# A change to a kernel

A Trainium2 kernel in Tile. Each change is traced through the code before it is run; then its result is given, and at the end why.

## The inputs

From the reference program:

~~~python
D_MODEL = 1024
BATCH = 1
SEQ = 1024
DEPTH = 1
N_MIXERS = 3
RMS_EPS = 1e-6
BLOCK = 128
NEG = -1e30
SWA_HEAD_DIM = 64
SWA_HEADS = D_MODEL // SWA_HEAD_DIM
SWA_KV_HEADS = SWA_HEADS // 8
SWA_GROUP = SWA_HEADS // SWA_KV_HEADS
WINDOW = 128
SB_HEAD_DIM = 64
SB_HEADS = D_MODEL // SB_HEAD_DIM
RET_QK_DIM = 256
RET_HEADS = D_MODEL // RET_QK_DIM
RET_V_DIM = 2 * RET_QK_DIM
D_FF = 4 * D_MODEL
N_A = len(range(0, DEPTH, N_MIXERS))
N_B = len(range(1, DEPTH, N_MIXERS))
N_C = len(range(2, DEPTH, N_MIXERS))
kernel_name = "hybrid_swa_stickbreak_retnet_trunk"
_drawn_inputs = setup_inputs
def setup_inputs(seed: int = 0) -> dict:
    key = jax.random.key(seed)
    ks = jax.random.split(key, 16)
    def dense(k, shape):
        return jax.random.normal(k, shape, jnp.float32) * (shape[-2] ** -0.5)
    def gain(k, shape):
        return 1.0 + 0.02 * jax.random.normal(k, shape, jnp.float32)
    swa_qkv_dim = (SWA_HEADS + 2 * SWA_KV_HEADS) * SWA_HEAD_DIM
    ret_in_dim = 2 * RET_HEADS * RET_QK_DIM + 2 * RET_HEADS * RET_V_DIM
    return {
        "x": jax.random.normal(ks[0], (BATCH, SEQ, D_MODEL), jnp.float32),
        "attn_norm": gain(ks[1], (DEPTH, D_MODEL)),
        "mlp_norm": gain(ks[2], (DEPTH, D_MODEL)),
        "final_norm": gain(ks[3], (D_MODEL,)),
        "swa_w_qkv": dense(ks[4], (N_A, D_MODEL, swa_qkv_dim)),
        "swa_sinks": 0.5 * jax.random.normal(ks[5], (N_A, SWA_HEADS), jnp.float32),
        "swa_w_o": dense(ks[6], (N_A, SWA_HEADS * SWA_HEAD_DIM, D_MODEL)),
        "sb_w_qkv": dense(ks[7], (N_B, D_MODEL, 3 * SB_HEADS * SB_HEAD_DIM)),
        "sb_w_o": dense(ks[8], (N_B, SB_HEADS * SB_HEAD_DIM, D_MODEL)),
        "ret_w_in": dense(ks[9], (N_C, D_MODEL, ret_in_dim)),
        "ret_w_o": dense(ks[10], (N_C, RET_HEADS * RET_V_DIM, D_MODEL)),
        "mlp_w_up": dense(ks[11], (DEPTH, D_MODEL, D_FF)),
        "mlp_w_down": dense(ks[12], (DEPTH, D_FF, D_MODEL)),
    }
def setup_inputs(seed=0):
    import zlib
    import numpy as np
    out = dict(_drawn_inputs(seed))
    spreads = {}
    factors = {'attn_norm': 5.903, 'mlp_norm': 8.462, 'final_norm': 26.979, 'swa_sinks': 82.082}
    for name, (base, spread) in spreads.items():
        noise = np.random.default_rng([zlib.crc32(name.encode()), seed]).standard_normal(out[name].shape)
        drawn = base * np.exp(spread * noise) if base else spread * noise
        out[name] = __import__('jax').numpy.asarray(drawn.astype(out[name].dtype))
    for name, factor in factors.items():
        out[name] = (out[name] * factor).astype(out[name].dtype)
    return out
~~~

## The kernel

This version passes the check below. Parts that the changes do not touch are left out, as marked.

~~~python
import numpy as np
import concourse.bass as bass
import concourse.tile as tile
from concourse import mybir
F32 = mybir.dt.float32
F32R = mybir.dt.float32r
I32 = mybir.dt.int32
AF = mybir.ActivationFunctionType
ALU = mybir.AluOpType
AX = mybir.AxisListType
PSUM = bass.MemoryType.PSUM
P = 128
T = 1024
DM = 1024
KT = DM // P
H = 16
HD = 64
NB = T // P
DFF = 4096
NG = DFF // (2 * P)
EPS = 1e-6
WARM = 9
Q0 = 4
RATE = 5.05
SCALE = HD ** -0.5
class Ordered:
    def __init__(self, tc, engine):
        self.tc, self.engine, self.ordered, self.prev = tc, engine, False, None
    def __getattr__(self, name):
        method = getattr(self.engine, name)
        def emit(*args, **kw):
            ins = method(*args, **kw)
            if self.ordered and self.prev is not None:
                self.tc.add_manual_dep(
                    ins.ins, self.prev,
                    mybir.DependencyInfo(mybir.DependencyClass.NoSync, mybir.DependencyReason.DATA), reason="order")
            self.prev = ins.ins.name if self.ordered else None
            return ins
        return emit
class Item:
    def __init__(self, first, second):
        self.steps = [first, second] if first else [second]
    def run(self):
        while self.steps:
            self.steps.pop(0)()
def trunk(tc, xT, gains, wqkv, wo, wup, wdn, bias_d, sinks_d, ident_d, mask_d, outT):
    nc = tc.nc
    v, s, g, pe = (Ordered(tc, e) for e in (nc.vector, nc.scalar, nc.gpsimd, nc.tensor))
    const = tc.alloc_tile_pool(name="const", bufs=1)
    big = tc.alloc_tile_pool(name="big", bufs=1)
    pmm = tc.alloc_tile_pool(name="pmm", bufs=2, space=PSUM)
    def atile(dt, name):
        return big.tile([P, 1024], dt, tag="A", name=name, bufs=16)
    def qtile(dt, name):
        return big.tile([P, 1024], dt, tag="Q", name=name, bufs=8)
    def otile(dt, name):
        return big.tile([P, 1024], dt, tag="O", name=name, bufs=6)
    def wtile(dt, name):
        return big.tile([P, 1024], dt, tag="W", name=name, bufs=6)
    def rtile(name):
        return big.tile([P, 1024], F32, tag="R", name=name, bufs=3)
    def mmtile(name):
        return pmm.tile([P, 512], F32, tag="mm", name=name)
    ident = const.tile([P, P], F32, name="ident")
    ones = const.tile([P, P], F32, name="ones")
    mask = const.tile([P, P], I32, name="mask")
    gn = const.tile([P, 3, KT], F32, name="gn")
    sinks = const.tile([P, KT, 4], F32, name="sinks")
    rq = const.tile([P, NB], F32, name="rq")
    eps = const.tile([P, 1], F32, name="eps")
    v.memset(ones, 1.0)
    v.memset(eps, EPS)
    tiny = []
    def mm(out, lhsT, rhs, start, stop, **kw):
        pe.matmul(out, lhsT=lhsT, rhs=rhs, start=start, stop=stop, **kw)
        if tiny:
            tiny.pop(0)()
    def tr(out, in_):
        pe.transpose(out, in_, ident)
    def wsplit(raw, hi, lo, sl):
        s.copy(hi[:, sl], raw[:, sl])
        v.tensor_tensor(lo[:, sl], raw[:, sl], hi[:, sl].bitcast(F32), op=ALU.subtract)
    def wload(src, alloc, name):
        raw = rtile(f"{name}_r")
        nc.sync.dma_start(raw, src)
        hi = alloc(F32R, f"{name}_h")
        lo = alloc(F32R, f"{name}_l")
        wsplit(raw, hi, lo, slice(0, 1024))
        return hi, lo
    def mm3(ps, w, x, sl, first, last):
        wh, wl = w
        xh, xl = x
        mm(ps, wh, xh[:, sl], first, False)
        mm(ps, wh, xl[:, sl], False, False)
        mm(ps, wl, xh[:, sl], False, last)
    def wsl(w, i):
        return w[0][:, i * P:(i + 1) * P], w[1][:, i * P:(i + 1) * P]
    def colsum(ps, sq, n, first, last):
        for b in range(n):
            mm(ps[:, b:b + 1], sq[:, b * P:(b + 1) * P], ones[:, 0:1], first and b == 0, last and b == n - 1,
               skip_group_check=True)
    def rstd(ps, n, name):
        st = const.tile([P, 4, NB], F32, tag="st", name=f"{name}_st", bufs=3)
        var, y0, b_, y = (st[:, i, 0:n] for i in range(4))
        s.activation(y, ps[:, 0:n], AF.Sqrt, bias=eps, scale=1.0 / DM)
        v.tensor_scalar(var, ps[:, 0:n], 1.0 / DM, EPS, op0=ALU.mult, op1=ALU.add)
        v.reciprocal(y0, y)
        v.tensor_tensor(b_, y0, y0, op=ALU.mult)
        v.scalar_tensor_tensor(b_, b_, -0.5, var, op0=ALU.mult, op1=ALU.mult)
        v.scalar_tensor_tensor(y, b_, 1.5, y0, op0=ALU.add, op1=ALU.mult)
        return y
    def diag(rn, b0, n, dg):
        v.tensor_tensor(dg[:, 0:n * P].rearrange("p (b c) -> p b c", b=n), ident.unsqueeze(1).to_broadcast([P, n, P]),
                        rn[:, b0:b0 + n].unsqueeze(2).to_broadcast([P, n, P]), op=ALU.mult)
    def bcast(n, ps, dg):
        mm(ps[:, 0:n * P], ones, dg[:, 0:n * P], True, True)
    att = tc.alloc_tile_pool(name="att", bufs=1)
    patt = tc.alloc_tile_pool(name="patt", bufs=1, space=PSUM)
    pe.ordered = True
    s.activation(rq, ones[:, 0:NB], AF.Square)
    warm = patt.tile([P, 512], F32, tag="pt", name="warm")
    for i in range(WARM):
        mm(warm[:, 0:P], ones, ones, True, True)
    def small(tag, name):
        return patt.tile([P, 512], F32, tag=tag, name=name)
    xg = []
    psk = patt.tile([P, 4, 256], F32, tag="S", name="psk", bufs=2)
    psv = patt.tile([P, 4, 256], F32, tag="S", name="psv", bufs=2)
    psk = psk.rearrange("p a b -> p (a b)")
    psv = psv.rearrange("p a b -> p (a b)")
    ssq, rbc = otile(F32, "ssq"), otile(F32, "rbc")
    HALVES = (slice(0, 512), slice(512, 1024))
    wkv = [(rtile(f"{n}_r"), wtile(F32R, f"{n}_h"), wtile(F32R, f"{n}_l")) for n in ("wk", "wv")]
    def kvpart(i, sl):
        raw, hi, lo = wkv[i]
        nc.sync.dma_start(raw[:, sl], wqkv[8 + i][:, sl])
        wsplit(raw, hi, lo, sl)
    xr = [qtile(F32, f"xr{k}") for k in range(KT)]
    sqs = {0: ssq}
    def squares(k):
        if k:
            sqs[k] = big.tile([P, 1024], F32, tag="PP", name=f"sq{k}", bufs=4)
        s.activation(sqs[k], xr[k], AF.Square)
        if 0 < k < 5:
            g.tensor_tensor(ssq, ssq, sqs[k], op=ALU.add)
        if k > 5:
            v.tensor_tensor(sqs[5], sqs[5], sqs[k], op=ALU.add)
        if k == KT - 1:
            v.tensor_tensor(ssq, ssq, sqs[5], op=ALU.add)
    n1_ps = small("pt", "n1_ps")
    rn = None
    for k in range(KT):
        xh = atile(F32R, f"xh{k}")
        xl = atile(F32R, f"xl{k}")
        for sl in HALVES if k == 0 else (slice(0, 1024),):
            nc.sync.dma_start(xr[k][:, sl], xT[:, k, sl])
            if k == 0 and sl.start == 0:
                nc.sync.dma_start(gn, gains)
                kvpart(0, slice(0, 256))
            s.activation(xh[:, sl], xr[k][:, sl], AF.Copy, scale=gn[:, 0, k:k + 1])
            v.scalar_tensor_tensor(xl[:, sl], xr[k][:, sl], gn[:, 0, k:k + 1], xh[:, sl].bitcast(F32),
                                   op0=ALU.mult, op1=ALU.subtract)
        for ka, sl in ((1, slice(256, 512)), (2, slice(512, 1024))):
            if k == ka:
# ... lines 165 to 168 left out
        if k == 3:
            nc.sync.dma_start(ident, ident_d)
            nc.sync.dma_start(mask, mask_d)
            nc.sync.dma_start(sinks, sinks_d)
        if k > 1:
            squares(k - 2)
        xg.append((xh, xl))
        if k == KT - 1:
            squares(k - 1)
            squares(k)
        for ps, w in ((psk, wkv[0]), (psv, wkv[1])):
            for sl in HALVES:
                mm3(ps[:, sl], wsl(w[1:], k), xg[k], sl, k == 0, k == KT - 1)
            if k == KT - 1 and rn is None:
                colsum(n1_ps, ssq, NB, True, True)
                rn = rstd(n1_ps, NB, "n1")
    qst, o_t, live, wts = {}, {}, {}, {}
    VV, KH, KL, h = [], [], [], []
    evq, prq, later = [], [], []
    mask_b = mask.unsqueeze(1).to_broadcast([P, 4, P])
    jobs = [("q", m) for m in range(KT)] + [("o", mp) for mp in range(4)]
    def item(queue, first, second):
        it = Item(first, second)
        queue.append(it)
        return it
    def misc(n, any_=True):
        while later:
            it = later.pop(0)
            if it.steps:
                it.steps.pop(0)()
        while n and (evq or (any_ and prq)):
            it = (evq or prq).pop(0)
            if it.steps:
                it.steps.pop(0)()
                later.append(it)
                n -= 1
    def flush(items):
        for it in items:
            it.run()
    def prepare(j):
        if j >= len(jobs) or j in wts:
            return
        kind, m = jobs[j]
        raw = rtile(f"w{j}_r")
        nc.sync.dma_start(raw, wqkv[m] if kind == "q" else wo[0, m])
        hi, lo = wtile(F32R, f"w{j}_h"), wtile(F32R, f"w{j}_l")
        wts[j] = (hi, lo, [item(
            prq, lambda sl=sl: s.copy(hi[:, sl], raw[:, sl]),
            lambda sl=sl: v.tensor_tensor(lo[:, sl], raw[:, sl], hi[:, sl].bitcast(F32), op=ALU.subtract))
            for sl in HALVES])
# ... lines 219 to 252 left out
                    def hi_part(ps=ps, sl=sl, a=a, b=b):
                        s.copy(a[0:64, sl], ps[0:64])
                        s.copy(b[64:128, sl], ps[64:128])
                    def lo_part(ps=ps, sl=sl, a=a, b=b):
                        v.tensor_tensor(a[64:128, sl], ps[0:64], a[0:64, sl].bitcast(F32), op=ALU.subtract)
                        v.tensor_tensor(b[0:64, sl], ps[64:128], b[64:128, sl].bitcast(F32), op=ALU.subtract)
# ... lines 259 to 266 left out
    def fill(n):
        for _ in range(n):
            if next(filler, 0) == 0:
                return False
        return True
    def u_sinks(u):
        pr, b = divmod(u, 4)
        if b == 0:
            bias = att.tile([P, 2, P], F32, tag="bias", name=f"bias{pr}", bufs=2)
            nc.sync.dma_start(bias, bias_d[pr])
            live["bias", pr] = bias
        t = att.tile([P, 4, P + 1], F32, tag="t", name=f"t{u}", bufs=4)
        sm = att.tile([P, 3, 4], F32, tag="sm", name=f"sm{u}", bufs=4)
        live["t", u], live["sm", u] = t, sm
        g.tensor_copy(t[:, :, P:P + 1], sinks[:, pr].unsqueeze(2))
        if b == 0:
            g.memset(t[:, 0:2, 0:P], -1e30)
    def u_scores(u):
        pr, b = divmod(u, 4)
        kg = pr // 4
        S = patt.tile([P, 4, 256], F32, tag="S", name=f"S{u}", bufs=2)
# ... lines 288 to 298 left out
    def u_take(u):
        b = u % 4
        S, tm = live["S", u], live["t", u][:, :, 0:P]
        if b:
            s.copy(tm, S[:, :, 0:P])
            v.copy_predicated(tm, mask_b, S[:, :, P:2 * P])
        else:
            s.copy(tm[:, 2:4], S[:, 2:4, 0:P])
            v.copy_predicated(tm[:, 0:2], mask_b[:, 0:2], S[:, 0:2, 0:P])
            v.copy_predicated(tm[:, 2:4], mask_b[:, 2:4], S[:, 2:4, P:2 * P])
    def u_bias(u):
        pr, b = divmod(u, 4)
        tm = live["t", u][:, :, 0:P]
        for bl in range(2):
            n = 2 * b + bl
            v.scalar_tensor_tensor(tm[:, 2 * bl:2 * bl + 2], tm[:, 2 * bl:2 * bl + 2], rq[:, n:n + 1],
                                   live["bias", pr], op0=ALU.mult, op1=ALU.add)
    def u_max(u):
        v.tensor_reduce(live["sm", u][:, 0], live["t", u], axis=AX.X, op=ALU.max, negate=True)
    def u_exp(u, slots):
        t, sm = live["t", u], live["sm", u]
        for i in slots:
            s.activation(t[:, i], t[:, i], AF.Exp, bias=sm[:, 0, i:i + 1], accum_out=sm[:, 1, i:i + 1])
    def u_norm(u):
        tm, sm = live["t", u][:, :, 0:P], live["sm", u]
        v.reciprocal(sm[:, 2], sm[:, 1])
        g.tensor_tensor(tm, tm, sm[:, 2].unsqueeze(2).to_broadcast([P, 4, P]), op=ALU.mult)
    def u_transpose(u):
        t = live["t", u]
        pt = patt.tile([P, 512], F32, tag="pt", name=f"pt{u}")
        for i in range(4):
            tr(pt[:, i * P:(i + 1) * P], t[:, i, 0:P])
        live["pt", u] = pt
    def u_split(u):
        pt = live["pt", u]
        hl = att.tile([P, 2, 512], F32R, tag="hl", name=f"hl{u}", bufs=2)
        live["hl", u] = hl
        s.copy(hl[:, 0], pt)
        v.tensor_tensor(hl[:, 1], pt, hl[:, 0].bitcast(F32), op=ALU.subtract)
    def u_masks(u):
        hl = live["hl", u]
        cp = []
        for nm_, co, op_ in (("cur", 1, ALU.is_ge), ("prv", -1, ALU.is_gt)):
            m_ = big.tile([P, 1024], F32R, tag="PP", name=f"{nm_}{u}", bufs=4).rearrange("p (a c) -> p a c", a=2)
            g.affine_select(out=m_.rearrange("p a (h q) -> p (a h) q", h=4),
                            in_=hl.bitcast(F32).rearrange("p a (h q) -> p (a h) q", h=4),
                            pattern=[[0, 8], [co, P]], compare_op=op_, fill=0.0,
                            base=0, channel_multiplier=-co)
            cp.append(m_)
        live["cp", u] = cp
    def u_values(u):
# ... lines 350 to 352 left out
        pv = patt.tile([P, 2, 2, P], F32, tag="pv", name=f"pv{u}")
# ... lines 354 to 363 left out
    def u_low(u):
        pv = live["pv", u]
        c = att.tile([P, 256], F32, tag="c", name=f"c{u}", bufs=2).rearrange("p (a q) -> p a q", a=2)
        live["c", u] = c
        s.copy(c[0:64], pv[64:128, :, 0])
        s.copy(c[64:128], pv[0:64, :, 1])
    def u_sum(u):
        pv, c = live["pv", u], live["c", u]
        for hd in range(2):
            rows = slice(hd * 64, hd * 64 + 64)
            v.tensor_tensor(c[rows], pv[rows, :, hd], c[rows], op=ALU.add)
    def u_high(u):
        pr, b = divmod(u, 4)
        if b == 0:
            alloc = otile if pr < 3 else ktile if pr == 3 else wtile if pr == 4 else atile
            o_t[pr] = (alloc(F32R, f"oh{pr}"), alloc(F32R, f"ol{pr}"))
        s.copy(o_t[pr][0][:, b * 256:b * 256 + 256], live["c", u].rearrange("p a q -> p (a q)"))
    def u_rest(u):
        pr, b = divmod(u, 4)
        hi, lo = (x[:, b * 256:b * 256 + 256] for x in o_t[pr])
        v.tensor_tensor(lo, live["c", u].rearrange("p a q -> p (a q)"), hi.bitcast(F32), op=ALU.subtract)
    def ktile(dt, name):
        return big.tile([P, 1024], dt, tag="K", name=name, bufs=4)
# ... lines 387 to 390 left out
    for hf in range(2):
        diag(rn, hf * 4, 4, dg1[hf])
    v.tensor_scalar(rq, rn, SCALE, None, op0=ALU.mult)
# ... lines 394 to 396 left out
    for hf in range(2):
        ps = small(("pv", "pt")[hf], f"n1_{hf}")
# ... lines 399 to 401 left out
    def kprep(kg, queue):
        kh = big.tile([P, 1024], F32R, tag="K", name=f"kh{kg}", bufs=4)
        kl = big.tile([P, 1024], F32R, tag="K", name=f"kl{kg}", bufs=4)
        src = slice(kg * 64, kg * 64 + 64)
        oth = slice(64 - kg * 64, 128 - kg * 64)
        def one(sl):
            s.copy(kh[src, sl], kf[src, sl])
            s.copy(kh[oth, sl], kh[src, sl].bitcast(F32))
        def two(sl):
            v.tensor_tensor(kl[src, sl], kf[src, sl], kh[src, sl].bitcast(F32), op=ALU.subtract)
            v.tensor_copy(kl[oth, sl], kl[src, sl].bitcast(F32))
# ... lines 413 to 415 left out
    def vprep(n):
        ps = small(("pt", "pv")[n % 2], f"vt{n}")
        tr(ps[:, 0:P], vT[:, n * P:(n + 1) * P])
        vv = att.tile([P, 2, 2, 64], F32R, name=f"vv{n}")
        pv_ = ps[:, 0:P].rearrange("p (g d) -> p g d", g=2)
        s.activation(vv[:, :, 0], pv_, AF.Copy, scale=rn[:, n:n + 1])
        v.scalar_tensor_tensor(vv[:, :, 1], pv_, rn[:, n:n + 1], vv[:, :, 0].bitcast(F32),
                               op0=ALU.mult, op1=ALU.subtract)
        VV.append(vv)
# ... lines 425 to 430 left out
    NU = 4 * KT
# ... lines 432 to 443 left out
        on = lambda u: 0 <= u < NU
# ... lines 445 to 488 left out
    mlp = tc.alloc_tile_pool(name="mlp", bufs=1)
    dram = tc.alloc_tile_pool(name="dram", bufs=1, space=bass.MemoryType.DRAM)
    pml = tc.alloc_tile_pool(name="pml", bufs=1, space=PSUM)
    BANKS = {"X": 3, "Z": 1, "Y": 2}
    def bank(tag, name):
        if tag == "mm":
            return mmtile(name)
        return pml.tile([P, 512], F32, tag=tag, name=name, bufs=BANKS[tag])
    def pptile(dt, name):
        return big.tile([P, 1024], dt, tag="PP", name=name, bufs=4)
    def two(tile_):
        return tile_.rearrange("p (a c) -> p a c", a=2)
    def temp(name):
        return mlp.tile([P, 2, 512], F32, tag="t4", name=name, bufs=6)
    def sqtile(name):
        return mlp.tile([P, 512], F32, tag="sq", name=name, bufs=4)
    def split1(src, alloc, name):
        t = two(alloc(F32R, name))
        s.copy(t[:, 0], src)
        v.tensor_tensor(t[:, 1], src, t[:, 0].bitcast(F32), op=ALU.subtract)
        return t[:, 0], t[:, 1]
    def split2(src, alloc, name):
        hi, lo = two(alloc(F32R, f"{name}_h")), two(alloc(F32R, f"{name}_l"))
        s.copy(hi, src)
        v.tensor_tensor(lo, src, hi.bitcast(F32), op=ALU.subtract)
        return [(hi[:, i], lo[:, i]) for i in range(2)]
    def mm3b(ps, w, x, c, first, last):
        (wh, wl), (xh, xl) = w, x
        c = slice(c * P, c * P + P)
        mm(ps, wh[:, c], xh, first, False, skip_group_check=True)
        mm(ps, wh[:, c], xl, False, False, skip_group_check=True)
        mm(ps, wl[:, c], xh, False, last, skip_group_check=True)
    hd = [dram.tile([P, T], F32, name=f"hd{m}") for m in range(KT)]
    hid = [[dram.tile([P, 2, 512], F32, name=f"hid{i}_{gg}") for gg in range(NG // 2)] for i in range(7)]
    stat = {}
    def stat_part(hf, i, n=3):
        if i == 0:
            stat["ps", hf] = bank("Y", f"n2s{hf}")
        ps, sq = stat["ps", hf], stat["sq", hf][i]
        for b in range(4):
            tiny.append(lambda b=b: pe.matmul(
                ps[:, b:b + 1], lhsT=sq[:, b * P:(b + 1) * P], rhs=ones[:, 0:1], start=i == 0 and b == 0,
                stop=i == n - 1 and b == 3, skip_group_check=True))
    def stat_sum(hf):
        while tiny:
            tiny.pop(0)()
        rn2 = rstd(stat["ps", hf], 4, f"n2_{hf}")
        dg = sqtile(f"dg2_{hf}")
        diag(rn2, 0, 4, dg)
        stat["dg", hf] = dg
    def stat_bcast(hf):
        ps = bank("Y", f"n2b{hf}")
        bcast(4, ps, stat.pop(("dg", hf)))
        return ps
    def square(m, hf):
        sl = HALVES[hf]
        sq = sqtile(f"sq2_{m}_{hf}")
        s.activation(sq, h[m][:, sl], AF.Square)
        parts = stat.setdefault(("sq", hf), [])
        if m in (0, 6, 7):
            parts.append(sq)
        else:
            g.tensor_tensor(parts[0], parts[0], sq, op=ALU.add)
    x1, x2, XP = [], [], {}
    def scaled(out, i, hf, rb):
        for e in range(2):
            m = 2 * i + e
            ins = v.scalar_tensor_tensor(out[:, e], h[m][:, HALVES[hf]], gn[:, 1, m:m + 1], rb,
                                         op0=ALU.mult, op1=ALU.mult)
        return ins
    def his(src, alloc, name):
        hi, lo = two(alloc(F32R, f"{name}_h")), two(alloc(F32R, f"{name}_l"))
        s.copy(hi, src)
        def los():
            v.tensor_tensor(lo, src, hi.bitcast(F32), op=ALU.subtract)
            return [(hi[:, i], lo[:, i]) for i in range(2)]
        return los
    def first_half(i, rb):
        xt = temp(f"x1_{i}")
        scaled(xt, i, 0, rb)
        x1.append(xt)
        return his(xt, qtile, f"xb{i}")
    def stored(i, hf):
        for m in (2 * i, 2 * i + 1):
            nc.sync.dma_start(hd[m][:, HALVES[hf]], h[m][:, HALVES[hf]])
    def second_half(i, rb):
        for m in (2 * i, 2 * i + 1):
            hm = h[m][:, HALVES[1]]
            v.scalar_tensor_tensor(hm, hm, gn[:, 1, m:m + 1], rb, op0=ALU.mult, op1=ALU.mult)
    def t_sums(i):
        ta = (temp if i < 2 else lambda n: two(atile(F32, n)))(f"ta{i}")
        v.tensor_tensor(ta[:, 1], h[2 * i][:, HALVES[1]], x1[i][:, 0], op=ALU.subtract)
        v.tensor_tensor(ta[:, 0], h[2 * i + 1][:, HALVES[1]], ta[:, 1], op=ALU.subtract)
        return ta
    def t3_sum(i):
        v.tensor_tensor(x1[i][:, 0], TA[i][:, 0], x1[i][:, 0], op=ALU.subtract)
    def t4_sum(i):
        v.tensor_tensor(x1[i][:, 1], x1[i][:, 1], TA[i][:, 0], op=ALU.subtract)
    def b22_split(i):
        XP["b22", i] = split1(h[2 * i + 1][:, HALVES[1]], atile if i else ktile, f"xc{i}")
    def ring(tags):
        n = [0]
        def alloc(dt, name):
            n[0] += 1
            return tags[(n[0] - 1) % len(tags)](dt, name)
        return alloc
    def ring_up():
        W, O = [wtile], [otile]
        return ring(W * 2 + O * 2 + [ktile, atile] + W * 4 + O * 2)
    WU = {}
    def up_first(p, alloc):
        raw = two(rtile(f"wu{p}a"))
        nc.sync.dma_start(raw, wup[p, 0])
        WU["a11", p], WU["a12", p] = split2(raw, alloc, f"wa{p}")
        return raw
    SUM = {}
    def up_sums(p, raw, alloc):
        if raw is None:
            raw = two(rtile(f"wu{p}c"))
            nc.sync.dma_start(raw, wup[p, 0])
        rw = two(rtile(f"wu{p}b"))
        nc.sync.dma_start(rw, wup[p, 1])
        sa, sb = alloc(f"sa{p}"), alloc(f"sb{p}")
        g.tensor_tensor(sb[:, 0], raw[:, 0], rw[:, 0], op=ALU.subtract)
        g.tensor_tensor(sa[:, 0], rw[:, 1], sb[:, 0], op=ALU.subtract)
        g.tensor_tensor(sa[:, 1], rw[:, 0], rw[:, 1], op=ALU.add)
        g.tensor_tensor(sb[:, 1], raw[:, 1], sa[:, 0], op=ALU.subtract)
        SUM[p] = rw, sa, sb
    def up_splits(p):
        rw, sa, sb = SUM.pop(p)
        WU["s2", p], WU["s1", p] = split2(sa, walloc, f"ws{p}")
        WU["a22", p] = split1(rw[:, 1], walloc, f"wb{p}")
        WU["s3", p], WU["s4", p] = split2(sb, walloc, f"wt{p}")
    def up_load(p):
        raw, rw = two(rtile(f"wu{p}c")), two(rtile(f"wu{p}b"))
        nc.sync.dma_start(raw, wup[p, 0])
        nc.sync.dma_start(rw, wup[p, 1])
        return raw, rw
    def up_sums_inplace(p, raw, rw):
        s2 = sqtile(f"s2_{p}")
        g.tensor_tensor(raw[:, 0], raw[:, 0], rw[:, 0], op=ALU.subtract)
        g.tensor_tensor(s2, rw[:, 1], raw[:, 0], op=ALU.subtract)
        g.tensor_tensor(rw[:, 0], rw[:, 0], rw[:, 1], op=ALU.add)
        g.tensor_tensor(raw[:, 1], raw[:, 1], s2, op=ALU.subtract)
        return s2
    PS, OUT = {}, {}
    TERM = {1: ("a11", "b11"), 2: ("a12", "b21"), 3: ("s4", "b22"), 4: ("a22", "t4"),
            5: ("s1", "t1"), 6: ("s2", "t2"), 7: ("s3", "t3")}
    def relu2(out, a):
        v.scalar_tensor_tensor(out, a, 0.0, a, op0=ALU.max, op1=ALU.mult)
    def up_mms(n, p, hooks={}):
        wn, xn = TERM[n]
        key = {1: "X", 6: "X", 7: "X", 4: "X", 2: "Z", 5: "Y", 3: "Y"}[n]
        first, last = n in (1, 2, 5), n in (4, 2, 3)
        if first:
            PS[key, p] = bank("mm" if n == 1 and p == 3 else key, f"u{key}{p}")
        for i in range(4):
            mm3b(PS[key, p], WU[wn, p], XP[xn, i], i, first and i == 0, last and i == 3)
            if i in hooks:
                hooks[i]()
    def store(n, p, ap):
        nc.sync.dma_start(hid[n - 1][p // 2][:, p % 2], ap)
    def c11_add(p):
        c11 = OUT["a", p][:, 0]
        v.tensor_tensor(c11, PS["Z", p], c11, op=ALU.add)
    def snapshot(n, p):
        if n == 1:
            OUT["a", p] = two(pptile(F32, f"oa{p}"))
        else:
            OUT["b", p] = temp(f"ob{p}")
        s.copy(OUT["a" if n == 1 else "b", p][:, 0], PS["X", p])
    def c11_relu(p):
        c11 = OUT["a", p][:, 0]
        s.activation(c11, c11, AF.Relu)
        s.activation(c11, c11, AF.Square)
        store(2, p, c11)
    def up_evac(n, p):
        ps = PS["Y" if n == 3 else "X", p]
# ... lines 667 to 686 left out
        elif n == 4:
# ... lines 688 to 691 left out
            store(4, p, d4)
            g.tensor_tensor(c21, c21, c22, op=ALU.add)
            store(7, p, c21)
        elif n == 3:
            c12, d6 = OUT["b", p][:, 0], OUT["b", p][:, 1]
            v.tensor_tensor(c12, ps, c12, op=ALU.add)
            relu2(c12, c12)
            v.tensor_tensor(d6, c11, c12, op=ALU.add)
            store(6, p, d6)
            g.tensor_tensor(c12, c12, c22, op=ALU.subtract)
            store(3, p, c12)
    def up_product(n, p):
        up_mms(n, p)
        if n != 5:
            up_evac(n, p)
    def ealloc(dt, name):
        return otile(dt, name)
    woa = [wtile] * 4 + [pptile] * 4
    def wo_load(mp):
        return wload(wo[1, mp], lambda dt, n: woa.pop(0)(dt, n), f"wo1_{mp}")
    ws = [wo_load(mp) for mp in range(4)]
    for p in range(3):
        up_first(p, ealloc)
    for p in range(2):
        up_sums(p, None, lambda name: two(ktile(F32, name)))
    obanks = ["mm", "X", "mm", "X", "X"]
    TA, LO = {}, {}
    def oblock(m, hf):
        ps = bank(obanks[(hf * KT + m) % 5], f"o1_{m}_{hf}")
        for kk in range(4):
            mm3(ps, wsl(ws[m // 2], (m % 2) * 4 + kk), o_t[4 + kk], HALVES[hf], kk == 0, kk == 3)
        return ps
    def oadd(m, hf, ps):
        v.tensor_tensor(h[m][:, HALVES[hf]], ps, h[m][:, HALVES[hf]], op=ALU.add)
        square(m, hf)
    for m in range(KT):
        oadd(m, 0, oblock(m, 0))
    for e in (v, s, g):
        e.ordered = True
    rb = None
    for m in range(KT):
        if m == 0:
            for i in range(3):
                stat_part(0, i)
        if m == 7:
            stat_part(1, 0)
        ps = oblock(m, 1)
        if m == 1:
            rb = stat_bcast(0)
        if 2 <= m < 5:
            LO[m - 1] = first_half(m - 1, rb)
        if 2 <= m < 6:
            XP["b11", m - 2], XP["b21", m - 2] = LO[m - 2]()
        if m == 6:
            WU["s2", 0], WU["s1", 0] = LO["ws0"]()
        oadd(m, 1, ps)
        if m == 0:
            stat_sum(0)
            for i in range(4):
                stored(i, 0)
            wu3 = two(rtile("wu3a"))
            nc.sync.dma_start(wu3, wup[3, 0])
        if m == 1:
            LO[0] = first_half(0, rb)
        if m in (3, 4):
            WU["a22", m - 3] = split1(SUM[m - 3][0][:, 1], wtile, f"wb{m - 3}")
        if m == 4:
            u2 = up_load(2)
        if m == 5:
            LO["ws0"] = his(SUM[0][1], wtile, "ws0")
        if m % 2 == 1:
            stored(m // 2, 1)
    s2_2 = up_sums_inplace(2, *u2)
    stat_part(1, 1)
    stat_part(1, 2)
    LO["wt0"] = his(SUM[0][2], wtile, "wt0")
    WU["s3", 0], WU["s4", 0] = LO["wt0"]()
    up_mms(1, 0)
    stat_sum(1)
    LO["wa3"] = his(wu3, ktile, "wa3")
    snapshot(1, 0)
    WU["a11", 3], WU["a12", 3] = LO["wa3"]()
    bc = []
    up_mms(2, 0, {2: lambda: bc.append(stat_bcast(1))})
    rb = bc[0]
    second_half(0, rb)
    LO["ws1"] = None
    for p in range(4):
        if p < 3:
            c11_add(p)
        TA[p] = t_sums(p)
        LO[p] = his(TA[p], atile, f"xt{p}")
        if p == 3:
            t3_sum(0)
            XP["t2", p], XP["t1", p] = LO[p]()
            t4_sum(0)
            break
        up_mms(1, p + 1)
        snapshot(1, p + 1)
        if p == 1:
            LO["ws1"] = his(SUM[1][1], otile, "ws1")
        second_half(p + 1, rb)
        XP["t2", p], XP["t1", p] = LO[p]()
        up_mms(2, p + 1)
    def t34(i, alloc):
        LO["xu", i] = his(x1[i], alloc, f"xu{i}")
    def t34_lo(i):
        XP["t3", i], XP["t4", i] = LO["xu", i]()
    t34(0, atile)
    up_mms(6, 0)
    WU["s2", 1], WU["s1", 1] = LO["ws1"]()
    t3_sum(1)
    t4_sum(1)
    snapshot(6, 0)
    t34(1, ktile)
    t34_lo(0)
    up_mms(5, 0)
    t3_sum(2)
    t4_sum(2)
    walloc = ring_up()
    s2h, s1h = walloc(F32R, "ws2_h"), walloc(F32R, "ws2_l")
    s2h, s1h = two(s2h), two(s1h)
    s.copy(s2h[:, 0], s2_2)
    s.copy(s1h[:, 0], u2[1][:, 0])
    t34_lo(1)
    up_mms(6, 1)
    snapshot(6, 1)
    t3_sum(3)
    t4_sum(3)
    t34(2, atile)
    t34(3, otile)
    v.tensor_tensor(s2h[:, 1], s2_2, s2h[:, 0].bitcast(F32), op=ALU.subtract)
    v.tensor_tensor(s1h[:, 1], u2[1][:, 0], s1h[:, 0].bitcast(F32), op=ALU.subtract)
    WU["s2", 2], WU["s1", 2] = (s2h[:, 0], s2h[:, 1]), (s1h[:, 0], s1h[:, 1])
    t34_lo(2)
    up_mms(5, 1)
    t34_lo(3)
    c11_relu(0)
    up_product(6, 2)
    LO["wt1"] = his(SUM[1][2], otile, "wt1")
    WU["a22", 2] = split1(u2[1][:, 1], walloc, "wb2")
    WU["s3", 1], WU["s4", 1] = LO["wt1"]()
    c11_add(3)
    u3 = up_load(3)
    for i in range(3):
        b22_split(i)
    def c22_sum(p):
        c22 = OUT["a", p][:, 1]
        OUT["d", p] = temp(f"od{p}")
        s.copy(c22, PS["X", p])
        v.tensor_tensor(c22, PS["Y", p], c22, op=ALU.add)
        relu2(c22, c22)
        store(5, p, c22)
    def d1_sum(p):
        c11, c22 = OUT["a", p][:, 0], OUT["a", p][:, 1]
        v.tensor_tensor(OUT["d", p][:, 0], c11, c22, op=ALU.add)
        store(1, p, OUT["d", p][:, 0])
    up_mms(7, 0)
    c22_sum(0)
    b22_split(3)
    c11_relu(1)
    LO["wt2"] = his(u2[0], walloc, "wt2")
    d1_sum(0)
    up_mms(7, 1)
    c22_sum(1)
    WU["s3", 2], WU["s4", 2] = LO["wt2"]()
    s2_3 = up_sums_inplace(3, *u3)
    d1_sum(1)
    up_product(4, 0)
    up_product(3, 0)
    c11_relu(2)
    up_product(4, 1)
    up_mms(5, 2)
    up_product(3, 1)
    c11_relu(3)
    WU["s2", 3] = split1(s2_3, walloc, "ws3a")
    WU["s1", 3] = split1(u3[1][:, 0], walloc, "ws3b")
    WU["a22", 3] = split1(u3[1][:, 1], walloc, "wb3")
    up_product(7, 2)
    WU["s3", 3], WU["s4", 3] = split2(u3[0], walloc, "wt3")
    up_product(6, 3)
    up_product(4, 2)
    EARLY = 4
    raw4 = up_first(EARLY, walloc)
    up_mms(5, 3)
    up_product(3, 2)
    up_sums(EARLY, raw4, temp)
    up_product(7, 3)
    for e in (v, s, g):
# ... lines 881 to 884 left out
    for p in range(EARLY, NG):
        nxt = p + 1
        order += [(6, p), (5, p), (7, p)]
        order += ([(1, nxt)] if nxt < NG else []) + [(4, p)] + ([(2, nxt)] if nxt < NG else []) + [(3, p)]
    for n, p in order:
        if n == 6 and p + 1 < NG:
# ... lines 891 to 894 left out
    DOWN = {1: (A11, A22, ALU.add), 4: (A22, None, None), 5: (A11, A12, ALU.add), 7: (A12, A22, ALU.subtract),
            2: (A21, A22, ALU.add), 3: (A11, None, None), 6: (A21, A11, ALU.subtract)}
    INTO = {1: ((0, 0, 1), (1, 1, 1)), 4: ((0, 0, 1), (1, 0, 1)), 5: ((0, 0, -1), (0, 1, 1)), 7: ((0, 0, 1),),
            2: ((1, 0, 1), (1, 1, -1)), 3: ((0, 1, 1), (1, 1, 1)), 6: ((1, 1, 1),)}
    SEQ = (4, 1, 5, 7, 2, 3, 6)
    def operands(n, gg, alloc):
        a, b, op = DOWN[n]
        xr_ = two((qtile if n == SEQ[0] else ktile)(F32, f"hr{n}_{gg}"))
        nc.sync.dma_start(xr_, hid[n - 1][gg])
        wr = two(rtile(f"wd{n}_{gg}"))
        nc.sync.dma_start(wr, wdn[a, gg])
        if op is not None:
            w2 = two(pptile(F32, f"we{n}_{gg}"))
            nc.sync.dma_start(w2, wdn[b, gg])
            wr_, wr = wr, temp(f"wf{n}_{gg}")
            v.tensor_tensor(wr, wr_, w2, op=op)
        return split2(wr, alloc, f"dw{n}_{gg}"), split2(xr_, alloc, f"dx{n}_{gg}")
    fin = {}
    def sumsq(key, parts, cols, eng):
        for m in parts:
            if key not in fin:
                fin[key] = sqtile(f"ssq3{key}")[:, 0:cols.stop - cols.start]
                s.activation(fin[key], h[m][:, cols], AF.Square)
            else:
                sq = sqtile(f"sq3_{key}_{m}")[:, 0:cols.stop - cols.start]
                s.activation(sq, h[m][:, cols], AF.Square)
                eng.tensor_tensor(fin[key], fin[key], sq, op=ALU.add)
    def finish(t0, t1, sums, tags):
        sl, n = slice(t0, t1), t1 - t0
        nb = n // P
        ps_s = bank(tags[0], f"n3_{t0}")
        for i, sq in enumerate(sums):
            colsum(ps_s, sq, nb, i == 0, i == len(sums) - 1)
        rn3 = rstd(ps_s, nb, f"n3_{t0}")
        dg = sqtile(f"dg{t0}")
        diag(rn3, 0, nb, dg)
        yield
        ps = bank(tags[1], f"n3b_{t0}")
        bcast(nb, ps, dg)
        for mp in range(4):
            yield
            out = temp(f"out{t0}_{mp}")
            for e in range(2):
                m = 2 * mp + e
                v.scalar_tensor_tensor(out[:, e, 0:n], h[m][:, sl], gn[:, 2, m:m + 1], ps[:, 0:n],
                                       op0=ALU.mult, op1=ALU.mult)
            nc.sync.dma_start(outT[:, 2 * mp:2 * mp + 2, sl], out[:, :, 0:n])
    def evac(n, ps4, c0, c1):
        for mp, ps in enumerate(ps4):
            for mb, hf, sign in INTO[n]:
                m = 2 * mp + mb
                dst = h[m][:, hf * 512 + c0:hf * 512 + c1]
                if sign > 0:
                    v.tensor_tensor(dst, ps, dst, op=ALU.add)
                else:
                    v.tensor_tensor(dst, dst, ps, op=ALU.subtract)
    def step(ps4, w, x, g_, order_):
        for mp in order_:
            mm3b(ps4[mp], w, x, mp, g_ == 0, g_ == NG - 1)
    for k, n in enumerate(SEQ[:-1]):
        tags = ("X", "X", "X", "Z") if k % 2 == 0 else ("Y", "Y", "mm", "mm")
        ps4 = [bank(t, f"d{n}_{mp}") for mp, t in enumerate(tags)]
        for gg in range(NG // 2):
            wv_, xv_ = operands(n, gg, walloc)
            for e in range(2):
                step(ps4, wv_[e], xv_[e], 2 * gg + e, range(4))
            if k == 5:
                sumsq("a", (gg,), HALVES[0], g)
        if k == 0:
            h = []
            for m in range(KT):
                hm = atile(F32, f"hr{m}")
                nc.sync.dma_start(hm, hd[m])
                h.append(hm)
        evac(n, ps4, 0, 512)
    n = SEQ[-1]
    keep = []
    last_tags = [qtile] * 8 + [atile] * 8 + [wtile] * 6 + [otile] * 6 + [pptile, pptile, ktile, ktile]
    banks = [bank("X", f"d{n}_{i}") for i in range(3)] + [bank("Z", f"d{n}_3")]
    ps_q = [[banks[2 * q + mp // 2][:, (mp % 2) * 256:(mp % 2) * 256 + 256] for mp in range(4)] for q in range(2)]
    def lalloc(dt, name):
        return last_tags.pop(0)(dt, name)
    def mmq(q, g_, mp, first):
        (wh, wl), (xh, xl) = keep[g_]
        c, tq = slice(mp * P, mp * P + P), slice(q * 256, q * 256 + 256)
        ps = ps_q[q][mp]
        mm(ps, wh[:, c], xh[:, tq], first, False, skip_group_check=True)
        mm(ps, wh[:, c], xl[:, tq], False, False, skip_group_check=True)
        mm(ps, wl[:, c], xh[:, tq], False, g_ == NG - 1, skip_group_check=True)
    fa = None
    for gg in range(NG // 2):
        wv_, xv_ = operands(n, gg, lalloc)
        for e in range(2):
            keep.append((wv_[e], xv_[e]))
            for mp in range(4):
                mmq(0, 2 * gg + e, mp, 2 * gg + e == 0 and mp % 2 == 0)
        if gg < 4:
            sumsq("b", (2 * gg,), HALVES[1], g)
        if gg == 4:
            fa = finish(0, 512, [fin["a"]], ("Y", "Y"))
        if gg >= 4 and gg % 2 == 0:
            next(fa)
    evac(n, ps_q[0], 0, 256)
    sumsq("c", (1, 3, 5, 7), slice(512, 768), v)
    fb = finish(512, 768, [fin["b"][:, 0:256], fin["c"]], ("mm", "mm"))
    for mp in range(4):
        for g_ in range(NG):
            mmq(1, g_, mp, g_ == 0 and mp % 2 == 0)
            if g_ in (5, 11):
                next(fa, None)
            if mp > 0 and g_ in (3, 13):
                next(fb, None)
        dst = h[2 * mp + 1][:, 768:1024]
        v.tensor_tensor(dst, ps_q[1][mp], dst, op=ALU.add)
        if mp < 3:
            sumsq("d", (2 * mp + 1,), slice(768, 1024), v)
        else:
            sq = sqtile("sq3_last")[:, 0:256]
            s.activation(sq, dst, AF.Square)
    for f in (fa, fb, finish(768, 1024, [fin["b"][:, 256:512], fin["d"], sq], ("Y", "Y"))):
        for _ in f:
            pass
    pml.release()
# ... lines 1018 to 1022 left out
def kernel(**inputs):
# ... lines 1024 to 1027 left out
    arrays = {
        "xT": x.T.reshape(KT, P, T).transpose(1, 0, 2),
        "gains": np.stack([a["attn_norm"][0], a["mlp_norm"][0], a["final_norm"]]).reshape(3, KT, P).transpose(2, 0, 1),
        "wqkv": a["swa_w_qkv"][0].reshape(KT, P, 10, P).transpose(2, 1, 0, 3).reshape(10, P, 1024),
        "wo": a["swa_w_o"][0].reshape(2, 4, P, 4, 2, P).transpose(0, 3, 2, 4, 1, 5).reshape(2, 4, P, 1024),
        "wup": a["mlp_w_up"][0].reshape(4, 2, P, NG, 2, P).transpose(3, 4, 2, 1, 0, 5).reshape(NG, 2, P, 2, 512),
        "wdn": a["mlp_w_down"][0].reshape(NG // 2, 2, 2, P, 4, 2, P).transpose(5, 2, 0, 3, 1, 4, 6).reshape(
            4, NG // 2, P, 2, 512),
        "sinks": np.broadcast_to(a["swa_sinks"][0].reshape(1, KT, 1, 2), (P, KT, 2, 2)).reshape(P, KT, 4),
    }
    idx = np.arange(P)
# ... lines 1039 to 1047 left out
    d = {n: nc.dram_tensor(n, x.shape, mybir.dt.from_np(x.dtype), kind="ExternalInput").ap() for n, x in arrays.items()}
    out = nc.dram_tensor("outT", (P, KT, T), F32, kind="ExternalOutput").ap()
# ... lines 1050 to 1055 left out
~~~

## The check

Each version is built for the chip and then run in the instruction-level simulator with its race detector on. The run must end, and the outputs must be finite and agree with the reference within bounds. A version can fail by a data race, a semaphore race, a deadlock, NaN or inf, wrong values, a read of memory that it has not written, or a refusal by the build. The simulator fills memory that was never written with NaN and refuses most reads of bytes that still belong to an earlier tile. Tile gives a tile its slot at its first write; tiles of one tag take their slots in the order in which the code first writes them, while other ready work may be reordered; a deadlock over slots is found when the kernel is built.

## Change 1, to the kernel above

~~~diff
--- before.py
+++ after.py
@@ -19,7 +19,7 @@
 DFF = 4096
 NG = DFF // (2 * P)
 EPS = 1e-6
-WARM = 9
+WARM = 11
 Q0 = 4
 RATE = 5.05
 SCALE = HD ** -0.5
@@ -118,7 +118,7 @@
     patt = tc.alloc_tile_pool(name="patt", bufs=1, space=PSUM)
     pe.ordered = True
     s.activation(rq, ones[:, 0:NB], AF.Square)
-    warm = patt.tile([P, 512], F32, tag="pt", name="warm")
+    warm = patt.tile([P, 512], F32, tag="pv", name="warm")
     for i in range(WARM):
         mm(warm[:, 0:P], ones, ones, True, True)
     def small(tag, name):
@@ -141,12 +141,8 @@
         if k:
             sqs[k] = big.tile([P, 1024], F32, tag="PP", name=f"sq{k}", bufs=4)
         s.activation(sqs[k], xr[k], AF.Square)
-        if 0 < k < 5:
-            g.tensor_tensor(ssq, ssq, sqs[k], op=ALU.add)
-        if k > 5:
-            v.tensor_tensor(sqs[5], sqs[5], sqs[k], op=ALU.add)
-        if k == KT - 1:
-            v.tensor_tensor(ssq, ssq, sqs[5], op=ALU.add)
+        if k:
+            v.tensor_tensor(ssq, ssq, sqs[k], op=ALU.add)
     n1_ps = small("pt", "n1_ps")
     rn = None
     for k in range(KT):
@@ -179,9 +175,17 @@
         for ps, w in ((psk, wkv[0]), (psv, wkv[1])):
             for sl in HALVES:
                 mm3(ps[:, sl], wsl(w[1:], k), xg[k], sl, k == 0, k == KT - 1)
-            if k == KT - 1 and rn is None:
-                colsum(n1_ps, ssq, NB, True, True)
-                rn = rstd(n1_ps, NB, "n1")
+                if k == 0 and ps is psk and sl.start == 0:
+                    for i in range(2):
+                        mm(warm[:, 0:P], ones, ones, True, True)
+            if k == KT - 1 and ps is psk:
+                for b in range(NB):
+                    tiny.append(lambda b=b: pe.matmul(
+                        n1_ps[:, b:b + 1], lhsT=ssq[:, b * P:(b + 1) * P], rhs=ones[:, 0:1], start=b == 0,
+                        stop=b == NB - 1, skip_group_check=True))
+    while tiny:
+        tiny.pop(0)()
+    rn = rstd(n1_ps, NB, "n1")
     qst, o_t, live, wts = {}, {}, {}, {}
     VV, KH, KL, h = [], [], [], []
     evq, prq, later = [], [], []
@@ -521,14 +525,15 @@
     hd = [dram.tile([P, T], F32, name=f"hd{m}") for m in range(KT)]
     hid = [[dram.tile([P, 2, 512], F32, name=f"hid{i}_{gg}") for gg in range(NG // 2)] for i in range(7)]
     stat = {}
-    def stat_part(hf, i, n=3):
-        if i == 0:
+    def stat_part(hf, i):
+        first, last = (i == 1, i == 0) if hf == 0 else (i == 0, i == 2)
+        if first:
             stat["ps", hf] = bank("Y", f"n2s{hf}")
         ps, sq = stat["ps", hf], stat["sq", hf][i]
         for b in range(4):
             tiny.append(lambda b=b: pe.matmul(
-                ps[:, b:b + 1], lhsT=sq[:, b * P:(b + 1) * P], rhs=ones[:, 0:1], start=i == 0 and b == 0,
-                stop=i == n - 1 and b == 3, skip_group_check=True))
+                ps[:, b:b + 1], lhsT=sq[:, b * P:(b + 1) * P], rhs=ones[:, 0:1], start=first and b == 0,
+                stop=last and b == 3, skip_group_check=True))
     def stat_sum(hf):
         while tiny:
             tiny.pop(0)()
@@ -548,7 +553,7 @@
         if m in (0, 6, 7):
             parts.append(sq)
         else:
-            g.tensor_tensor(parts[0], parts[0], sq, op=ALU.add)
+            (v if hf == 0 and m == 5 else g).tensor_tensor(parts[0], parts[0], sq, op=ALU.add)
     x1, x2, XP = [], [], {}
     def scaled(out, i, hf, rb):
         for e in range(2):
@@ -562,6 +567,13 @@
         def los():
             v.tensor_tensor(lo, src, hi.bitcast(F32), op=ALU.subtract)
             return [(hi[:, i], lo[:, i]) for i in range(2)]
+        return los
+    def his1(src, alloc, name):
+        x = two(alloc(F32R, name))
+        s.copy(x[:, 0], src)
+        def los():
+            v.tensor_tensor(x[:, 1], src, x[:, 0].bitcast(F32), op=ALU.subtract)
+            return x[:, 0], x[:, 1]
         return los
     def first_half(i, rb):
         xt = temp(f"x1_{i}")
@@ -584,8 +596,10 @@
         v.tensor_tensor(x1[i][:, 0], TA[i][:, 0], x1[i][:, 0], op=ALU.subtract)
     def t4_sum(i):
         v.tensor_tensor(x1[i][:, 1], x1[i][:, 1], TA[i][:, 0], op=ALU.subtract)
-    def b22_split(i):
-        XP["b22", i] = split1(h[2 * i + 1][:, HALVES[1]], atile if i else ktile, f"xc{i}")
+    def b22_his(i):
+        LO["xc", i] = his1(h[2 * i + 1][:, HALVES[1]], atile if i > 1 else ktile, f"xc{i}")
+    def b22_lo(i):
+        XP["b22", i] = LO["xc", i]()
     def ring(tags):
         n = [0]
         def alloc(dt, name):
@@ -594,7 +608,7 @@
         return alloc
     def ring_up():
         W, O = [wtile], [otile]
-        return ring(W * 2 + O * 2 + [ktile, atile] + W * 4 + O * 2)
+        return ring(W * 2 + O * 2 + [atile, atile] + W + O * 2 + W * 3)
     WU = {}
     def up_first(p, alloc):
         raw = two(rtile(f"wu{p}a"))
@@ -716,9 +730,11 @@
         up_sums(p, None, lambda name: two(ktile(F32, name)))
     obanks = ["mm", "X", "mm", "X", "X"]
     TA, LO = {}, {}
-    def oblock(m, hf):
+    def oblock(m, hf, late=None):
         ps = bank(obanks[(hf * KT + m) % 5], f"o1_{m}_{hf}")
         for kk in range(4):
+            if late and kk == 2:
+                late()
             mm3(ps, wsl(ws[m // 2], (m % 2) * 4 + kk), o_t[4 + kk], HALVES[hf], kk == 0, kk == 3)
         return ps
     def oadd(m, hf, ps):
@@ -731,30 +747,29 @@
     rb = None
     for m in range(KT):
         if m == 0:
-            for i in range(3):
+            for i in (1, 2, 0):
                 stat_part(0, i)
-        if m == 7:
-            stat_part(1, 0)
-        ps = oblock(m, 1)
+        ps = oblock(m, 1, (lambda: stat_part(1, 0)) if m == 7 else None)
+        if m == 0:
+            stat_sum(0)
         if m == 1:
             rb = stat_bcast(0)
         if 2 <= m < 5:
             LO[m - 1] = first_half(m - 1, rb)
         if 2 <= m < 6:
             XP["b11", m - 2], XP["b21", m - 2] = LO[m - 2]()
-        if m == 6:
-            WU["s2", 0], WU["s1", 0] = LO["ws0"]()
+        if m in (3, 4):
+            WU["a22", m - 3] = LO["wb", m - 3]()
         oadd(m, 1, ps)
         if m == 0:
-            stat_sum(0)
             for i in range(4):
                 stored(i, 0)
             wu3 = two(rtile("wu3a"))
             nc.sync.dma_start(wu3, wup[3, 0])
         if m == 1:
             LO[0] = first_half(0, rb)
-        if m in (3, 4):
-            WU["a22", m - 3] = split1(SUM[m - 3][0][:, 1], wtile, f"wb{m - 3}")
+        if m in (1, 2):
+            LO["wb", m - 1] = his1(SUM[m - 1][0][:, 1], wtile, f"wb{m - 1}")
         if m == 4:
             u2 = up_load(2)
         if m == 5:
@@ -764,11 +779,10 @@
     s2_2 = up_sums_inplace(2, *u2)
     stat_part(1, 1)
     stat_part(1, 2)
-    LO["wt0"] = his(SUM[0][2], wtile, "wt0")
-    WU["s3", 0], WU["s4", 0] = LO["wt0"]()
+    LO["wa3"] = his(wu3, wtile, "wa3")
+    WU["s2", 0], WU["s1", 0] = LO["ws0"]()
     up_mms(1, 0)
     stat_sum(1)
-    LO["wa3"] = his(wu3, ktile, "wa3")
     snapshot(1, 0)
     WU["a11", 3], WU["a12", 3] = LO["wa3"]()
     bc = []
@@ -788,10 +802,14 @@
             break
         up_mms(1, p + 1)
         snapshot(1, p + 1)
-        if p == 1:
+        if p == 0:
+            LO["wt0"] = his(SUM[0][2], otile, "wt0")
+        if p == 2:
             LO["ws1"] = his(SUM[1][1], otile, "ws1")
         second_half(p + 1, rb)
         XP["t2", p], XP["t1", p] = LO[p]()
+        if p == 0:
+            WU["s3", 0], WU["s4", 0] = LO["wt0"]()
         up_mms(2, p + 1)
     def t34(i, alloc):
         LO["xu", i] = his(x1[i], alloc, f"xu{i}")
@@ -827,14 +845,19 @@
     up_mms(5, 1)
     t34_lo(3)
     c11_relu(0)
+    LO["wt1"] = his(SUM[1][2], wtile, "wt1")
+    LO["wb", 2] = his1(u2[1][:, 1], walloc, "wb2")
+    b22_his(0)
+    WU["s3", 1], WU["s4", 1] = LO["wt1"]()
+    WU["a22", 2] = LO["wb", 2]()
     up_product(6, 2)
-    LO["wt1"] = his(SUM[1][2], otile, "wt1")
-    WU["a22", 2] = split1(u2[1][:, 1], walloc, "wb2")
-    WU["s3", 1], WU["s4", 1] = LO["wt1"]()
+    b22_his(1)
+    b22_lo(0)
     c11_add(3)
     u3 = up_load(3)
-    for i in range(3):
-        b22_split(i)
+    b22_lo(1)
+    b22_his(2)
+    b22_his(3)
     def c22_sum(p):
         c22 = OUT["a", p][:, 1]
         OUT["d", p] = temp(f"od{p}")
@@ -848,7 +871,8 @@
         store(1, p, OUT["d", p][:, 0])
     up_mms(7, 0)
     c22_sum(0)
-    b22_split(3)
+    b22_lo(2)
+    b22_lo(3)
     c11_relu(1)
     LO["wt2"] = his(u2[0], walloc, "wt2")
     d1_sum(0)
@@ -856,9 +880,9 @@
     c22_sum(1)
     WU["s3", 2], WU["s4", 2] = LO["wt2"]()
     s2_3 = up_sums_inplace(3, *u3)
-    d1_sum(1)
     up_product(4, 0)
     up_product(3, 0)
+    d1_sum(1)
     c11_relu(2)
     up_product(4, 1)
     up_mms(5, 2)
@@ -931,6 +955,16 @@
         yield
         ps = bank(tags[1], f"n3b_{t0}")
         bcast(nb, ps, dg)
+        if t1 == T:
+            rb = ps[:, 0:n].unsqueeze(1)
+            for i in range(2):
+                k, hg = 4 - i, hgs[i]
+                v.tensor_tensor(hg[:, 0:k], hg[:, 0:k], rb.to_broadcast([P, k, n]), op=ALU.mult)
+                if i:
+                    v.scalar_tensor_tensor(hg[:, k], h[7][:, sl], gn[:, 2, 7:8], ps[:, 0:n],
+                                           op0=ALU.mult, op1=ALU.mult)
+                nc.sync.dma_start(outT[:, 4 * i:4 * i + 4, sl], hg)
+            return
         for mp in range(4):
             yield
             out = temp(f"out{t0}_{mp}")
@@ -971,7 +1005,7 @@
     keep = []
     last_tags = [qtile] * 8 + [atile] * 8 + [wtile] * 6 + [otile] * 6 + [pptile, pptile, ktile, ktile]
     banks = [bank("X", f"d{n}_{i}") for i in range(3)] + [bank("Z", f"d{n}_3")]
-    ps_q = [[banks[2 * q + mp // 2][:, (mp % 2) * 256:(mp % 2) * 256 + 256] for mp in range(4)] for q in range(2)]
+    ps_q = [[banks[2 * q + mp % 2][:, (mp // 2) * 256:(mp // 2) * 256 + 256] for mp in range(4)] for q in range(2)]
     def lalloc(dt, name):
         return last_tags.pop(0)(dt, name)
     def mmq(q, g_, mp, first):
@@ -982,12 +1016,13 @@
         mm(ps, wh[:, c], xl[:, tq], False, False, skip_group_check=True)
         mm(ps, wl[:, c], xh[:, tq], False, g_ == NG - 1, skip_group_check=True)
     fa = None
+    hgs = []
     for gg in range(NG // 2):
         wv_, xv_ = operands(n, gg, lalloc)
         for e in range(2):
             keep.append((wv_[e], xv_[e]))
             for mp in range(4):
-                mmq(0, 2 * gg + e, mp, 2 * gg + e == 0 and mp % 2 == 0)
+                mmq(0, 2 * gg + e, mp, 2 * gg + e == 0 and mp < 2)
         if gg < 4:
             sumsq("b", (2 * gg,), HALVES[1], g)
         if gg == 4:
@@ -999,7 +1034,7 @@
     fb = finish(512, 768, [fin["b"][:, 0:256], fin["c"]], ("mm", "mm"))
     for mp in range(4):
         for g_ in range(NG):
-            mmq(1, g_, mp, g_ == 0 and mp % 2 == 0)
+            mmq(1, g_, mp, g_ == 0 and mp < 2)
             if g_ in (5, 11):
                 next(fa, None)
             if mp > 0 and g_ in (3, 13):
@@ -1008,6 +1043,10 @@
         v.tensor_tensor(dst, ps_q[1][mp], dst, op=ALU.add)
         if mp < 3:
             sumsq("d", (2 * mp + 1,), slice(768, 1024), v)
+            if mp % 2 == 0:
+                hgs.append(temp(f"hg{mp}").rearrange("p a c -> p (a c)").rearrange("p (a c) -> p a c", a=4))
+            for m in (2 * mp, 2 * mp + 1) if mp < 2 else (4, 5, 6):
+                s.activation(hgs[m // 4][:, m % 4], h[m][:, 768:1024], AF.Copy, scale=gn[:, 2, m:m + 1])
         else:
             sq = sqtile("sq3_last")[:, 0:256]
             s.activation(sq, dst, AF.Square)
~~~

### Trace

1. The hunks, in the diff's order.
 - WARM goes from 9 to 11, and `warm` moves from PSUM tag "pt" to "pv".
 - `squares`: every sum of `ssq` is now on `v`, and `sqs[5]` is no longer a partial sum.
 - Key/value loop: two extra warm matmuls. The column sums into `n1_ps` go through `tiny`, and `rstd` moves after the loop.
 - `stat_part`: half 0 runs parts 1, 2, 0. `square` uses `v` for m=5 of half 0.
 - `his1` is new, and `b22_split` becomes `b22_his`/`b22_lo`, with xc0 and xc1 in tag K and xc2 and xc3 in A.
 - `ring_up` becomes W W O O A A W O O W W W.
 - `oblock` gains `late`, and `stat_sum(0)` moves before `oadd(0,1)`.
 - wb0/wb1 copies move to m=1,2 and their low parts to m=3,4. The ws0 low part moves after the loop.
 - wa3 goes K to W, wt0 goes W to O inside the p loop, ws1 moves to p=2, wt1 goes O to W, and `d1_sum(1)` is later.
 - Last product: `ps_q` is remapped, `mp < 2` sets start, and `hgs` tiles in t4 carry the final 256 columns.

2. Warm and norm 1. Both "pv" shapes are 2 KiB, one bank. The late warm writes come at k=0, before any other "pv" tile. `n1_ps` is now the first "pt" tile. Can the sum read `ssq` too early? At k=7 `squares(6)` and `squares(7)` are emitted before the products, so Tile sees those writes before the eight tiny matmuls. Six pop in the psv products and `while tiny` issues two. Column 0 has start=True, and columns 1 to 7 meet cleared bits and overwrite. `rstd` follows all eight.

3. PP in that loop: sq1 to sq7 share four slots, and each is released by one add on `v`. No add waits for a later square, so the slots turn over.

4. Norm 2, half 0. `parts` is [sum of 0..5, sq6, sq7]. Part 1 gives first=True and makes the Y bank, part 2 continues, and part 0 with b=3 stops. The 12 tinies pop in the 12 matmuls of `oblock(0,1)`, and then `stat_sum(0)` runs. The sq tag (4 slots) now writes dg2_0 before sq2_0_1; by then all readers of half 0 are issued. In half 1, `late` at kk=2 leaves six matmuls for four tinies. Parts[0] was complete after `oadd(5,1)`. dg2_1 comes when parts 0, 6, 7 and s2_2 hold the four slots; the tinies in `up_mms(1,0)` free three, ahead of `stat_sum(1)`.

5. Tag W, 6 slots, `v`, `s`, `g` and `pe` ordered. At the start ws[0] and ws[1] hold 4 and o_t[4] holds 2. wb0 (m=1) and wb1 (m=2) need ws[0], last read in `oblock(1,1)`, already issued. ws0_h (m=5) needs ws[1], read last in `oblock(3,1)`. After the loop the first writes are wa3_h, ws0_l, wa3_l: one slot from ws[1], two from o_t[4] after `oblock(7,1)`. Full at 6, with no wait on a later PE instruction. ws2_h/ws2_l then take wa3's slots (last read `up_mms(2,3)`), and wt1_h/wt1_l take ws0's (last read `up_mms(5,0)`).

6. Tag R, 3 slots: wu0b, wu1b, wu3a. The `up_load(2)` at m=4 needs two. The wb0 and wb1 low parts at m=3 and m=4 are emitted before it. `up_load(3)` needs wu3a (done at wa3_l) and wu2b (done at `LO["wb", 2]()`, before `up_product(6, 2)`). Both are free.

7. Tag O, 6 slots: wa0, wa1, wa2. wt0 is written at p=0, after `up_mms(2,0)`, and takes wa0's. ws1_h is at p=2 and takes wa1's after `up_mms(2,1)`. xu3 takes wa2's. Then wb2 and wt2_h take ws1's, free after `up_mms(5,1)`. wb3 and wt3_h take wt0's, free after `up_product(3,0)`. No copy on `s` waits for a matmul that needs that same copy.

8. Tag K, 4 slots: sa0, sb0, sa1, sb1. xu1_h/xu1_l take sa0 (read by ws0) and sb0 (read by wt0 at p=0). xc0 takes sa1, released by the ws1 low part. xc1 needs sb1: its last read is `LO["wt1"]()`, and `b22_his(1)` stands after it. The order is tight but correct.

9. Tag A, 16 slots. Where `h` is allocated is left out; take the worse case, A. Before the b22 splits it holds xt0..3 (8), xu0 (2), xu2 (2) and odd h (4) = 16. xc2 and xc3 need two: `b22_lo(0)` and `b22_lo(1)` release h1 and h3, and both precede `b22_his(2)` and `b22_his(3)`. wt2_l and ws3a need h5 and h7, released by `b22_lo(2)` and `b22_lo(3)` before `LO["wt2"]()`. The permanent load is 14 plus the ring's 2, exactly 16.

10. Ring in steady state: W 6, O 4, A 2, total 12 as before. The first cycle ends with ws3b, wt3_l, wa4_h, wa4_l in W, whose slots came free by `up_mms(5,2)` and `up_product(3,1)`. The calls at `if n == 6` are left out. K leaves the ring.

11. Names and values. `WU["s3", 0]` is set at p=0, before `up_mms(7, 0)`. `XP["b22", 0..3]` exists before `up_product(3, 0)`. Does the late `d1_sum(1)` read changed data? c22 of p=1 is altered only in p=1 evacuations, and `up_product(4, 1)` follows it. The body of that evacuation is partly left out.

12. Remapped banks. q=0: mp0 and mp2 share bank 0 at columns 0 and 256, mp1 and mp3 bank 1. At g=0 mp0 and mp1 start, while mp2 and mp3 come later with start False. By the Trainium skill's PSUM page, start clears the whole 2 KiB bank's bits, and a matmul without it overwrites where they are clear. q=1: mp2 begins after all of mp0, its columns' bits still clear and mp0's data untouched. The read of mp0's columns against mp2's writes is the same tile, so Tile orders them.

13. Output tail. hg0 receives m=0..3 after mp=0 and mp=1, each odd m after its add. hg2 receives 4, 5, 6 after mp=2. Even m had their last addition in product 3. In `finish`, i=0 gives k=4, and i=1 gives k=3 plus `hg[:, 3]` from h[7], written after mp=3. The multiply has one PSUM and one SBUF input, [P,k,256] on both. The DMA shape is [P,4,256]. Two of six t4 slots stay held and four serve the other outputs, freed by their DMAs.

14. Weighing: no fault stands. The riskiest access is the first write of xc2 in the full A tag, closed by `b22_lo(0)` and `b22_lo(1)` before `b22_his(2)`; next is xc1 in K, closed by `LO["wt1"]()`. The remaining doubt is a slot deadlock through left-out lines. The forecast is that the check passes.

Verdict before the run: it passes the check (chance of passing: 84 in 100).

### Result

The version passed the check. It also gave the right result on a Trainium2 chip.

## Why change 1 passed

A near version deadlocked:

~~~text
DeadlockException: Deadlock detected!
Tile wu3b_3660 (needed by I-3662, InstDMACopy from kernel.py::639) is waiting for a slot of tag 'R' of pool 'big' (bufs=3); all of that tag's slots are held by wu2b_3292, wu2c_3291, wu3c_3659.
Tile wt1_l_3633 (needed by I-3639, InstTensorTensor from kernel.py::32) is waiting for a slot of tag 'O' of pool 'big' (bufs=6); all of that tag's slots are held by wb2_3635, wt0_h_3438, wt0_l_3439, wt1_h_3632, xu3_h_3609, xu3_l_3610.
Tile xc1_3655 (needed by I-3656, InstTensorCopy from kernel.py::32) is waiting for a slot of tag 'K' of pool 'big' (bufs=4); all of that tag's slots are held by sb1_2998, xc0_3637, xu1_h_3566, xu1_l_3567.
[cut]
~~~

From that version to this one:

~~~diff
--- before.py
+++ after.py
@@ -609,5 +609,5 @@
     def ring_up():
         W, O = [wtile], [otile]
-        return ring(W * 2 + O * 2 + [atile, atile] + W * 2 + O * 2 + W * 2)
+        return ring(W * 2 + O * 2 + [atile, atile] + W + O * 2 + W * 3)
     WU = {}
     def up_first(p, alloc):
@@ -846,5 +846,5 @@
     t34_lo(3)
     c11_relu(0)
-    LO["wt1"] = his(SUM[1][2], otile, "wt1")
+    LO["wt1"] = his(SUM[1][2], wtile, "wt1")
     LO["wb", 2] = his1(u2[1][:, 1], walloc, "wb2")
     b22_his(0)
~~~

The tightest place is `LO["wt1"] = his(SUM[1][2], wtile, "wt1")`. `wt1_l` is first written by `WU["s3", 1], WU["s4", 1] = LO["wt1"]()`, after the copy that writes wb2. In the near version wt1 used `otile`. Tag O then held wt0_h, wt0_l, xu3_h, xu3_l, wt1_h and wb2: all six slots, as the message lists.

The wt0 tiles carry s3 and s4 of p=0 and stay until `up_product(3, 0)`. That product also reads `XP["b22", 1]`, so it needs xc1. The message has xc1 waiting in tag K behind sb1, which the `wt1_l` subtraction still has to read. That closes the cycle. The R wait likely follows from it: wu2b is still to be read by wb2's low part, queued behind `wt1_l` on the ordered vector engine.

With `wtile`, wt1_h and wt1_l take the slots of ws0_h and ws0_l, last read by `up_mms(5, 0)`. O then holds wt0, xu3 and wb2, leaving one slot for wt2_h. The subtraction runs, sb1 is released and xc1 gets its slot. The ring edit keeps the first six positions, so it does not touch the tiles named. The rule, a slot at first write in code order, comes from the stated check; the holders come from the message.

The trace in hindsight. The forecast was right. Step 5 decided it ("wt1_h/wt1_l take ws0's"), with steps 7 and 8 giving the O slots and xc1's dependence on sb1; the message confirms the K holders.

Step 4 is false at "the tinies in `up_mms(1,0)` free three". They free two: part 0's four matmuls go out in `oblock(7,1)`, and `up_mms(1, 0)` issues eight for parts 1 and 2. The slot for dg2_1 is free anyway.

Step 14 ranked xc2 in A first; the near run broke at `wt1_l` in O, with xc1 also waiting. Step 9 assumed where `h` is allocated, and steps 10 and 11 rested partly on left-out lines. The result settles the doubt about a slot deadlock for this version.

To carry over. When a split's high and low tiles are first written at different times and their tag changes, list the tag's holders at the low tile's first write, including tiles written in between. If they fill the tag, check that at least one holder's last reader does not depend on that low write.
